# A change to a kernel

A Trainium2 kernel in raw Bass. Each change is traced through the code before it is run; then its result is given, and at the end why.

## The inputs

From the reference program:

~~~python
D_MODEL = 1024
BATCH = 1
SEQ = 1024
DEPTH = 1
D_PLE = 256
GLA_HEADS = 4
GLA_DK = 64
GLA_DV = 128
GLA_KEY = GLA_HEADS * GLA_DK
GLA_VAL = GLA_HEADS * GLA_DV
GLA_GATE_RANK = 16
GLA_GATE_NORM = 16.0
GLA_CHUNK = 64
POOL_WINDOWS = (2, 4, 8, 16)
POOL_GROUPS = len(POOL_WINDOWS)
POOL_WIDTH = D_MODEL - GLA_VAL
POOL_GC = POOL_WIDTH // POOL_GROUPS
D_MIX = GLA_VAL + POOL_WIDTH
D_IN = 2 * GLA_KEY + 2 * GLA_VAL + GLA_GATE_RANK + POOL_WIDTH
D_FF = ((8 * D_MODEL + 3 * 256 - 1) // (3 * 256)) * 256
EPS = 1e-6
kernel_name = "hybrid_gla_multiscale_pool_block"
_drawn_inputs = setup_inputs
def setup_inputs(seed: int = 0) -> dict:
    key = jax.random.key(seed)
    ks = jax.random.split(key, 20)
    f32 = jnp.float32
    def nrm(k, shape, fan_in):
        return jax.random.normal(k, shape, f32) * (fan_in ** -0.5)
    def gain(k, shape):
        return 1.0 + 0.02 * jax.random.normal(k, shape, f32)
    return {
        "x": jax.random.normal(ks[0], (BATCH, SEQ, D_MODEL), f32),
        "p": jax.random.normal(ks[1], (DEPTH, BATCH, SEQ, D_PLE), f32),
        "ln_mix": gain(ks[2], (DEPTH, D_MODEL)),
        "w_in": nrm(ks[3], (DEPTH, D_MODEL, D_IN), D_MODEL),
        "w_gate_lr": nrm(ks[4], (DEPTH, GLA_GATE_RANK, GLA_KEY), GLA_GATE_RANK),
        "b_gate": 0.1 * jax.random.normal(ks[5], (DEPTH, GLA_KEY), f32),
        "gla_norm": gain(ks[6], (DEPTH, GLA_DV)),
        "w_pool": nrm(ks[7], (DEPTH, POOL_GROUPS, POOL_GC, POOL_GC), POOL_GC),
        "pool_scale": gain(ks[8], (DEPTH, POOL_WIDTH)),
        "w_out": nrm(ks[9], (DEPTH, D_MIX, D_MODEL), D_MIX),
        "ln_ffn": gain(ks[10], (DEPTH, D_MODEL)),
        "w_ffn_gate": nrm(ks[11], (DEPTH, D_MODEL, D_FF), D_MODEL),
        "w_ffn_up": nrm(ks[12], (DEPTH, D_MODEL, D_FF), D_MODEL),
        "w_ffn_down": nrm(ks[13], (DEPTH, D_FF, D_MODEL), D_FF),
        "ln_ple": gain(ks[14], (DEPTH, D_MODEL)),
        "w_ple_gate": nrm(ks[15], (DEPTH, D_MODEL, D_MODEL), D_MODEL),
        "w_ple_proj": nrm(ks[16], (DEPTH, D_PLE, D_MODEL), D_PLE),
        "ln_final": gain(ks[17], (D_MODEL,)),
    }
def setup_inputs(seed=0):
    import zlib
    import numpy as np
    out = dict(_drawn_inputs(seed))
    spreads = {}
    factors = {'ln_mix': 3.132,
     'b_gate': 3.434,
     'gla_norm': 66.372,
     'pool_scale': 59.291,
     'ln_ffn': 13.971,
     'ln_ple': 200.0,
     'ln_final': 23.755,
     'w_ple_gate': 24.136,
     'p': 8.0,
     'w_ple_proj': 8.0}
    for name, (base, spread) in spreads.items():
        noise = np.random.default_rng([zlib.crc32(name.encode()), seed]).standard_normal(out[name].shape)
        drawn = base * np.exp(spread * noise) if base else spread * noise
        out[name] = __import__('jax').numpy.asarray(drawn.astype(out[name].dtype))
    for name, factor in factors.items():
        out[name] = (out[name] * factor).astype(out[name].dtype)
    return out
~~~

## The kernel

This version passes the check below. Parts that the changes do not touch are left out, as marked.

~~~python
from contextlib import ExitStack
import concourse.bass as bass
from concourse import mybir
F32 = mybir.dt.float32
F32R = mybir.dt.float32r
U32 = mybir.dt.uint32
ALU = mybir.AluOpType
ACT = mybir.ActivationFunctionType
P = 128
T = 1024
D = 1024
KT = D // P
TC = 512
NC = T // TC
C = 128
NCH = T // C
HEADS, DK, DV = 4, 64, 128
KEY, VAL = HEADS * DK, HEADS * DV
KP = KEY // P
RANK = 16
PLE = 256
FF = 2816
BW = 256
BT = BW // P
WINDOWS = (2, 4, 8, 16)
NG = len(WINDOWS)
HK = KT // 2
EW = HK * P
RING = 6
EPS = 1e-6
LEVELS = (64, 32, 16, 8, 4, 2, 1)
NEAR = len(LEVELS) - 1
GROUPS = FF // BW
KB = 1024
# ... lines 35 to 56 left out
NORM_FILLS = 2 * NC
# ... lines 58 to 62 left out
def const_rows():
    import numpy as np
    ident = np.eye(P, dtype=np.float32)
# ... lines 66 to 75 left out
def hybrid_block(nc, x_t, p_t, gains_in, w_in, w_gate_lr, b_gate, w_pool, w_out, w_ffn_gate, w_ffn_up,
                 w_ffn_down, w_ple_gate, w_ple_proj, consts, out):
    ctx = ExitStack()
    with ctx:
        A0 = 2 * KB
        B0, H0, W0, S0 = A0 + 64 * KB, A0 + 128 * KB, A0 + 160 * KB, A0 + 208 * KB
        def at(name, shape, offset, dt=F32):
            return nc.alloc_sbuf_tensor_at(name, shape, dt, offset=offset)
# ... lines 84 to 87 left out
        def operand(name, offset):
            return at(name + "_hi", [P, HK, TC], offset, F32R), at(name + "_lo", [P, HK, TC], offset + 8 * KB, F32R)
        t2_hi, t2_lo = operand("t2", A0)
        t3_hi, t3_lo = operand("t3", A0 + 16 * KB)
        t4_hi, t4_lo = operand("t4", A0 + 32 * KB)
        f12 = at("f12", [P, HK, TC], A0 + 16 * KB)
# ... lines 94 to 99 stand in the diff
        g_raw = [at(f"g_raw{s}", [P, KT * BW], A0 + o * KB) for s, o in enumerate((0, 40))]
        g_hi = [at(f"g_hi{s}", [P, KT * BW], A0 + o * KB, F32R) for s, o in enumerate((8, 24))]
        g_lo = [at(f"g_lo{s}", [P, KT * BW], A0 + o * KB, F32R) for s, o in enumerate((16, 32))]
        z = at("z", [P, 16, T], B0)
        pre = at("pre", [P, NCH, KEY], B0 + 48 * KB)
# ... lines 105 to 112 left out
        t1_hi, t1_lo = operand("t1", B0)
        t1_raw = at("t1_raw", [P, HK, TC], B0 + 8 * KB)
        b11_hi, b11_lo = operand("b11", B0 + 16 * KB)
        b21_hi, b21_lo = operand("b21", B0 + 32 * KB)
        b22_hi, b22_lo = operand("b22", B0 + 48 * KB)
# ... lines 118 to 132 left out
        raw_a = at("raw_a", [P, HK, BW], W0 + 24 * KB)
        raw_b = at("raw_b", [P, HK, BW], W0 + 28 * KB)
        raw_d = at("raw_d", [P, BT, D // 2], W0 + 12 * KB)
        s1_sum = at("s1_sum", [P, HK, P], W0 + 32 * KB)
        c_s1 = at("c_s1", [P, TC], W0 + 16 * KB)
        c_s2 = at("c_s2", [P, TC], W0 + 18 * KB)
        c_s5 = at("c_s5", [P, TC], W0 + 46 * KB)
        up_c = at("up_c", [P, T], W0 + 20 * KB)
# ... lines 141 to 154 left out
        rms_all = sm("rms_all", [P, T])
        ident = sm("ident", [P, P])
        ones = sm("ones", [P, P])
# ... lines 158 to 160 left out
        stat = sm("stat", [P, 4, KT])
# ... lines 162 to 169 left out
        last = sm("last", [P, KP, NCH])
# ... lines 171 to 173 left out
        sums = sm("sums", [P, T])
        gate_c = at("gate_c", [P, BT, T], squares_at)
# ... lines 176 to 179 left out
        class Ring:
            def __init__(self, name, first):
                self.filled, self.drained, self.first = sem(name + "_filled"), sem(name + "_drained"), first
            def bank(self, n):
                return pb[self.first + n % 4]
            def claim(self, n):
                if not isinstance(n, int) or n >= 4:
                    nc.tensor.wait_ge(self.drained, n - 3)
        def u_in(b):
            return 6 + 4 * (b - 2)
# ... lines 190 to 200 stand in the diff
        a_landed, b_landed, d_landed = sem("a_landed"), sem("b_landed"), sem("d_landed")
        ent_hi, ent_lo, sum_done = sem("ent_hi"), sem("ent_lo"), sem("sum_done")
        prod_done, copy_done, c_done = sem("prod_done"), sem("copy_done"), sem("c_done")
        t1_diff, f12_ready, t_sum, t_hi, t_lo = sem("t1_diff"), sem("f12_ready"), sem("t_sum"), sem("t_hi"), sem("t_lo")
        gate_scaled, up_scaled = sem("gate_scaled"), sem("up_scaled")
# ... lines 206 to 216 left out
        root_ready, recip_ready, diag_ready = sem("root_ready"), sem("recip_ready"), sem("diag_ready")
# ... lines 218 to 227 left out
        f_hi_done, f_lo_done, f_sq, f_sum = sem("f_hi_done"), sem("f_lo_done"), sem("f_sq"), sem("f_sum")
        gate_silu, gu_ready, gu_hi_ready, gu_lo_ready = (
            sem("gate_silu"), sem("gu_ready"), sem("gu_hi_ready"), sem("gu_lo_ready"))
# ... lines 231 to 239 left out
        OUT_AT = {out_tile(n): n for n in range(16)}
        def pair_order(n, half):
            return 4 * (n // 2) + 2 * half + n % 2
        def ple_tile(n):
            return (n // NC, n % NC) if n < 12 else (6 + n % 2, (n - 12) // 2)
        def both(c):
# ... lines 246 to 257 stand in the diff
        N_C = 4 * 2 * GROUPS
        a11, a21 = raw_a[:, :, 0:P], raw_a[:, :, P:2 * P]
# ... lines 260 to 265 stand in the diff
            return raw_d[:, :, (j % 2) * BW:(j % 2 + 1) * BW]
        def down_weights(e):
            return r_hi[e % RING][:].rearrange("p (k n) -> p k n", k=BT), r_lo[e % RING][:].rearrange("p (k n) -> p k n", k=BT)
        def f_place(m, c):
            hi, lo = {(0, 0): (b11_hi, b11_lo), (0, 1): (t1_hi, t1_lo), (1, 0): (b21_hi, b21_lo),
# ... lines 271 to 273 left out
        def _(sp):
            def load(s, n, dst, src):
                if not (isinstance(n, int) and n == 0):
                    sp.wait_ge(w_lo_ready[s], n)
                sp.dma_start(dst, src).then_inc(w_landed[s], 16)
# ... lines 279 to 306 left out
            def residual(k):
                sp.dma_start(h[:, k, :], x_t[k]).then_inc(x_back[k], 16)
            sp.wait_ge(aux.filled, FILL["o", 7] + 1)
            for k in range(KT // 2):
                residual(k)
            sp.wait_ge(o_scaled, 8)
            sp.wait_ge(aux.filled, F_MIX_END)
# ... lines 314 to 317 left out
            def matrix_half(w, i, half, dst, landed, free):
                sp.wait_ge(*free)
                sp.dma_start(dst[:], w[i][:, half * HK * BW:(half + 1) * HK * BW].rearrange("p (k n) -> p k n", k=HK)
                             ).then_inc(landed, 16)
            def down_half(i, half, free):
                sp.wait_ge(*free)
                sp.dma_start(raw_d[:], w_ffn_down[i].rearrange("p (k n) -> p k n", k=BT)[:, :, half * (D // 2):(half + 1) * (D // 2)]
# ... lines 325 to 339 stand in the diff
                sp.dma_start(g_raw[b % 2][:], w_ple_gate[b]).then_inc(g_landed[b % 2], 16)
            def proj_load(b):
                sp.dma_start(pp_raw[:], w_ple_proj[b]).then_inc(pp_landed, 16)
            sp.wait_ge(prod_done, N_PROD)
            gate_load(0)
            gate_load(1)
            sp.wait_ge(ent_lo, END + 4)
            sp.dma_start(p_raw[:], p_t.rearrange("k p t -> p k t")).then_inc(p_landed, 16)
            proj_load(0)
            for b in range(1, 4):
                if b < 3:
                    sp.wait_ge(g_lo_ready[(b + 1) % 2], 1)
                    gate_load(b + 1)
                sp.wait_ge(pp_lo_ready, b)
                proj_load(b)
            for c, normed in enumerate((y_first, y_second)):
                for k in range(KT):
                    sp.wait_ge(normed, k + 1)
                    sp.dma_start(out[k][:, both(c)], h[:, k, both(c)]).then_inc(out_stored, 16)
            sp.wait_ge(out_stored, 16 * NC * KT)
        @block.gpsimd
        def _(pool):
# ... lines 362 to 375 left out
            def windowed(g):
# ... lines 377 to 380 left out
                for d in range(g + 1):
                    sh, dst = 1 << d, window[:, d % 2, :]
# ... lines 383 to 410 left out
            for c in range(NC):
                pool.wait_ge(y_hi, c + 1)
                nc.gpsimd.tensor_tensor(mix_lo[:, HEADS:KT, both(c)], z[:, Z_U:Z_U + NG, both(c)],
                                        mix_hi[:, HEADS:KT, both(c)].bitcast(F32), ALU.subtract).then_inc(y_lo, 1)
            for b in range(NB + 1, NB + 4):
                block_lo(b)
            def entry_lo(first, q, src):
                pool.wait_ge(ent_hi, first + (q + 1))
                kts = src.shape[1]
# ... lines 420 to 442 stand in the diff
                    entry_lo(d * 18, D_FIRST + 7 + j, down_piece(j))
                matrix_lo(d * 18, D_FIRST + 9, d * 8 + 12, d * 32 + 48)
                for j in range(2):
                    entry_lo(d * 18, D_FIRST + 16 + j, down_piece(j))
# ... lines 447 to 452 left out
            def proj_lo(b):
                pool.wait_ge(pp_hi_ready, b + 1)
                nc.gpsimd.tensor_tensor(pp_lo[:], pp_raw[:], pp_hi[:].bitcast(F32), ALU.subtract).then_inc(pp_lo_ready, 1)
            gate_lo(0)
            proj_lo(0)
            pool.wait_ge(gu_ready, 2 * GROUPS)
# ... lines 459 to 462 left out
            for n in range(16):
# ... lines 464 to 467 left out
                else:
                    pool.wait_ge(e_sum, n)
                    nc.gpsimd.tensor_tensor(total, total, sq, ALU.add).then_inc(e_sum, 1)
# ... lines 471 to 473 left out
            pool.wait_ge(aux.drained, F_NORM4 + 2)
# ... lines 475 to 479 left out
        def _(act):
            def hi_weights(s, n, size, used=None):
# ... lines 482 to 484 left out
                nc.scalar.copy(w_hi[s][:, 0:size], w_raw[s][:, 0:size]).then_inc(w_hi_ready[s], 1)
            def block_hi(b):
                s, n = slot_of(b)
                used = None
                if b >= 2:
# ... lines 490 to 496 stand in the diff
                nc.scalar.activation(hi[:, m, both(c)], h[:, m, both(c)], ACT.Copy,
                                     scale=gains[:, gain, m:m + 1]).then_inc(hi_sem, 1)
            def square(n, m, c, sq_sem, sum_sem):
                if n >= 2:
# ... lines 501 to 510 left out
            nc.scalar.copy(w_hi[1][:, 0:half], w_raw[1][:, 0:half]).then_inc(first_hi, 1)
            nc.scalar.copy(w_hi[1][:, half:], w_raw[1][:, half:]).then_inc(w_hi_ready[1], 1)
# ... lines 513 to 570 left out
            def mix_hi_o(c):
                for hd in range(HEADS):
                    act.wait_ge(aux.drained, FILL["ot", 4 * c + hd] + 1)
                    nc.scalar.copy(mix_hi[:, hd, both(c)], gated[:, hd, both(c)]).then_inc(o_hi, 1)
# ... lines 575 to 588 left out
            block_hi(NB + 1)
            mix_hi_o(1)
            def entry_hi(q, src, *waits):
                for w in waits:
# ... lines 593 to 602 stand in the diff
                act.wait_ge(prod_done, prods7 + (idx + 1))
                if idx == 0:
                    act.wait_ge(c_done, c4)
                if idx == 5:
                    act.wait_ge(c_done, c4 + 1)
                dst, bank = {0: (c_s1, BANK_X), 1: (c_s5, BANK_W), 4: (c_s2, BANK_X), 5: (c_s1, BANK_V)}[idx]
                nc.scalar.copy(dst[:], bank[:]).then_inc(copy_done, 1)
            def gate_act(g2, k):
                act.wait_ge(gate_scaled, g2 + (k + 1))
                nc.scalar.activation(gate_c[:, k, :], gate_c[:, k, :], ACT.Silu).then_inc(gate_silu, 1)
# ... lines 613 to 618 stand in the diff
                act.wait_ge(proj.drained, U_OUT + n + 1)
                m, c = out_tile(n)
                hi, lo = f_place(m, c)
                if (m // HK, c) == (0, 1):
                    act.wait_ge(t1_diff, m + 1)
                    src = t1_raw[:, m, :]
                else:
# ... lines 626 to 665 stand in the diff
                        return [(prod_done, d * 14 + 14), (aux.filled, d * 16 + F_DOWN)]
                    if q < 7:
                        return [(prod_done, d * 14 + (14 + q + 1))]
                    if q < 9:
# ... lines 670 to 741 left out
                    nc.scalar.activation(h[:, m, both(c)], h[:, m, both(c)], ACT.Copy, scale=gains[:, 3, m:m + 1]
                                         ).then_inc(h_gained, 1)
            root(3, 1)
        @block.vector
# ... lines 746 to 752 stand in the diff
            def norm_diag(norm, c):
                dve.wait_ge(root_ready, 2 * norm + c + 1)
                r = stat[:, 3, 4 * c:4 * c + 4]
                V.reciprocal(r, stat[:, 1, 4 * c:4 * c + 4]).then_inc(recip_ready, 1)
                dve.wait_ge(recip_ready, 2 * norm + c + 1)
                V.tensor_tensor(sums[:, both(c)].rearrange("p (t c) -> p t c", c=P),
# ... lines 759 to 765 stand in the diff
                for c in range(NC):
                    norm_var(f0, c)
                    norm_diag(norm, c)
                    norm_take(f0, c)
                dve.wait_ge(aux.drained, f0 + NORM_FILLS)
            def lo_tile(n, m, c, gain, hi, lo, hi_sem, lo_sem):
# ... lines 772 to 775 left out
            def add_squares(n, m, c, sq_sem, sum_sem):
                dve.wait_ge(sq_sem, n + 1)
                if m == 0:
                    V.tensor_copy(sums[:, both(c)], squares[:, n % 2, :]).then_inc(sum_sem, 1)
# ... lines 780 to 866 left out
            def drain(kind, n):
# ... lines 868 to 926 left out
                else:
                    s, r, c = LEVELS[kind], n % 2, n // 2
                    dst = attn[:, r, 4 * c:4 * c + 4, :, :].rearrange("p t a (n s) -> p (t a) n s", s=2 * s)
                    dst = dst[:, :, :, s:2 * s]
# ... lines 931 to 1017 left out
            def f_feed(n):
                m, c = out_tile(n)
                hi, lo = f_place(m, c)
                dve.wait_ge(f_hi_done, n + 1)
                V.scalar_tensor_tensor(out=lo, in0=t1_raw[:, m, :] if (m // HK, c) == (0, 1) else h[:, m, both(c)],
                                       scalar=gains[:, 1, m:m + 1], in1=hi.bitcast(F32), op0=ALU.mult, op1=ALU.subtract
                                       ).then_inc(f_lo_done, 1)
                add_squares(n, m, c, f_sq, f_sum)
            for n in range(16):
                m, c = out_tile(n)
                dve.wait_ge(x_back[m], 16)
                dve.wait_ge(proj.filled, U_OUT + n + 1)
                V.tensor_tensor(h[:, m, both(c)], h[:, m, both(c)], proj.bank(U_OUT + n)[:], ALU.add
                                ).then_inc(proj.drained, 1)
                if (m // HK, c) == (0, 1):
                    dve.wait_ge(proj.drained, U_OUT + n + 1)
                    V.tensor_tensor(t1_raw[:, m, :], h[:, m, both(1)], h[:, m, both(0)], ALU.subtract
                                    ).then_inc(t1_diff, 1)
                if n:
                    f_feed(n - 1)
            f_feed(15)
# ... lines 1039 to 1053 stand in the diff
                                ).then_inc(t_lo, 1)
            def c_tile(dst, idx, prods7, c4, k):
                bank, copied, need = {0: (BANK_Y, c_s1, 1), 1: (BANK_W, c_s2, 3), 2: (BANK_X, c_s5, 3), 3: (BANK_X, c_s1, 4)}[k]
# ... lines 1057 to 1062 stand in the diff
                    c_tile(gate_c[:, 0, both(1)], 5, prods7, c4, 1)
                else:
# ... lines 1065 to 1071 stand in the diff
                    c_tile(up_c[:, both(1)], 5, prods7, c4, 1)
                else:
                    dve.wait_ge(gu_ready, g2 + 1)
# ... lines 1075 to 1084 stand in the diff
            def ffn_add(d, n, m, c):
# ... lines 1086 to 1107 stand in the diff
                for row in range(2):
# ... lines 1109 to 1122 stand in the diff
                    e_low(n - 1)
            e_low(15)
            norm_var(F_NORM3, 0)
            norm_diag(2, 0)
            norm_take(F_NORM3, 0)
            norm_var(F_NORM3, 1)
            dve.wait_ge(aux.drained, F_NORM3 + 3)
            for pair in range(8):
                ns = (2 * pair, 2 * pair + 1)
                for n in ns:
                    if n == 1:
                        norm_diag(2, 1)
                        norm_take(F_NORM3, 1)
                        dve.wait_ge(aux.drained, F_NORM3 + 4)
                    u = U_PLE + pair_order(n, 0)
                    dve.wait_ge(proj.filled, u + 1)
# ... lines 1139 to 1163 left out
        def _(pe):
            M = nc.tensor.matmul
# ... lines 1166 to 1169 left out
            def unit(n, w_h, w_l, tiles, m, x_h, x_l, c, kts=KT, ready=None):
                wh = w_h[:, 0:kts * tiles * P].rearrange("p (k n) -> p k n", k=kts)
                wl = w_l[:, 0:kts * tiles * P].rearrange("p (k n) -> p k n", k=kts)
# ... lines 1173 to 1178 left out
                i.then_inc(proj.filled, 1)
            def v_unit(n, s, j):
                wh, wl = (w[s][:].rearrange("p (k n) -> p k n", k=KT) for w in (w_hi, w_lo))
                for t in (2 * j, 2 * j + 1):
                    bank, rows = proj.bank(n)[:, (t % 2) * BW:(t % 2 + 1) * BW], slice(t * C, (t + 1) * C)
                    for k in range(KT):
# ... lines 1185 to 1191 stand in the diff
                    i = M(aux.bank(f)[:, t:t + 1], sums[:, (4 * c + t) * P:(4 * c + t + 1) * P], ones[:, 0:1],
                          start=True, stop=True)
# ... lines 1194 to 1200 stand in the diff
                f = FILL[kind, n]
                r, c = n % 2, n // 2
                rows = slice(r * DK, (r + 1) * DK)
                if kind == "o" and n == 0:
# ... lines 1205 to 1307 left out
            for b in range(2, NB):
                s, n = slot_of(b)
                pe.wait_ge(w_lo_ready[s], n + 1)
# ... lines 1311 to 1321 left out
            for b in range(4):
                s, n = slot_of(NB + b)
                pe.wait_ge(w_lo_ready[s], n + 1)
                for j in range(4):
                    u = U_OUT + 4 * b + j
                    proj.claim(u)
                    m, c = out_tile(4 * b + j)
# ... lines 1329 to 1335 stand in the diff
                wh, wl = weights(q)
                for k in range(HK):
                    if ready is not None:
# ... lines 1339 to 1366 stand in the diff
                cols = slice((m % 2) * P, (m % 2 + 1) * P)
                for k in range(BT):
                    i = split3(aux.bank(F_DOWN + n)[:], wh[:, k, cols], wl[:, k, cols], g_h[:, k, both(c)], g_l[:, k, both(c)],
                               k == 0, k == BT - 1)
                i.then_inc(aux.filled, 1)
            def down_half(d, half):
                for j in (2 * half, 2 * half + 1):
                    q = D_FIRST + 7 + 7 * half + j
# ... lines 1375 to 1382 stand in the diff
                down_half(d, 0)
                matrix(d * 18, D_FIRST + 9, d * 8 + 12)
                down_half(d, 1)
            pe.wait_ge(gu_lo_ready, 2 * GROUPS)
            for n in range(16):
                m, c = n % KT, n // KT
                if c == 0 and m % 2 == 0:
                    pe.wait_ge(ent_lo, END + m // 2 + 1)
                down_unit(GROUPS - 1, END + m // 2, n, m, c, end_hi, end_lo)
            pe.wait_ge(c_done, N_C)
            for pair in range(8):
# ... lines 1394 to 1396 left out
                for n in ns:
# ... lines 1398 to 1400 left out
                    unit(u, g_hi[s], g_lo[s], BT, m % 2, e_hi, e_lo, c,
                         ready=(lambda k: pe.wait_ge(e_lo_done, KT * n + k + 1)) if n < 2 else None)
# ... lines 1403 to 1467 left out
~~~

## The check

Each version is built for the chip and then run in the instruction-level simulator with its race detector on. The run must end, and the outputs must be finite and agree with the reference within bounds. A version can fail by a data race, a semaphore race, a deadlock, NaN or inf, wrong values, a read of memory that it has not written, or a refusal by the build. The simulator fills memory that was never written with NaN and refuses most reads of bytes that still belong to an earlier tile. The race detector takes semaphore waits and drains, with what follows from them, as order. Queue order serves between TensorE's matmuls and transposes, except in the row-tile case below; on another engine it does not order a compute instruction's write after an earlier compute instruction's read, whatever the distance. It also counts as data races, when nothing orders them, two engines on one PSUM bank and 32-partition quadrant, reads included; two matmuls from different row tiles of one tiling mode into one bank and quadrant; and two Pool instructions in which different Q7 cores both read or both write the same 16 partitions, the cores being counted from each operand's start partition. A wait on an engine's compute instruction covers its earlier compute instructions. Most reads of SBUF or PSUM bytes last written under another tensor's name are refused, padding included.

## Change 1, to the kernel above

~~~diff
--- before.py
+++ after.py
@@ -94,6 +94,9 @@
         t2_raw, t3_raw, t4_raw = (at(f"t{j}_raw", [P, HK, TC], A0 + o * KB) for j, o in ((2, 8), (3, 24), (4, 40)))
         gu_hi = at("gu_hi", [P, BT, T], A0 + 48 * KB, F32R)
         gu_lo = at("gu_lo", [P, BT, T], A0 + 56 * KB, F32R)
+        raw_a0 = at("raw_a0", [P, HK, BW], A0 + 48 * KB)
+        raw_b0 = at("raw_b0", [P, HK, BW], A0 + 52 * KB)
+        c_s50 = at("c_s50", [P, TC], A0 + 56 * KB)
         end_hi = at("end_hi", [P, BT, T], A0 + 24 * KB, F32R)
         end_lo = at("end_lo", [P, BT, T], A0 + 32 * KB, F32R)
         ple_t = at("ple_t", [P, 2, TC], A0 + 48 * KB)
@@ -190,11 +193,12 @@
         U_OUT = u_in(NB)
         U_PLE = U_OUT + 16
         F_NORM1, F_NORM2 = 0, F_MIX_END
-        F_DOWN = F_NORM2 + NORM_FILLS
+        F_DOWN = F_NORM2 + 3
         F_NORM3 = F_DOWN + 16 * GROUPS
         F_NORM4 = F_NORM3 + NORM_FILLS
         proj, aux = Ring("proj", 0), Ring("aux", 4)
         BANK_X, BANK_W, BANK_Y, BANK_V = (proj.bank(U_OUT + 12 + j) for j in range(4))
+        OPEN_X, OPEN_W, OPEN_V = (BANK_X, BANK_V), (BANK_W, aux.bank(F_NORM2 + 3)), BANK_Y
         w_landed = [sem(f"w_landed{s}") for s in range(2)]
         w_hi_ready = [sem(f"w_hi_ready{s}") for s in range(2)]
         w_lo_ready = [sem(f"w_lo_ready{s}") for s in range(2)]
@@ -246,12 +250,11 @@
             return slice(c * TC, (c + 1) * TC)
         def slot_of(b):
             return b % 2, b // 2
-        def sums_fill(f0, c):
-            return f0 + c if f0 == F_NORM2 else f0 + 2 * c
-        def spread_fill(f0, c):
-            return f0 + 2 + c if f0 == F_NORM2 else f0 + 2 * c + 1
         def first_entry(mat):
-            return 7 * mat if mat < 2 else D_FIRST + 18 * (mat // 2 - 1) + 9 * (mat % 2)
+            return D_FIRST + 18 * (mat // 2 - 1) + 9 * (mat % 2)
+        OPENING = [(0, 0), (0, 1), (0, 2), (0, 3), (1, 0), (1, 1), (1, 2), (1, 3),
+                   (0, 4), (0, 5), (0, 6), (1, 4), (1, 5), (1, 6)]
+        OPEN_AT = {key: e for e, key in enumerate(OPENING)}
         D_FIRST = 14
         END = D_FIRST + 18 * (GROUPS - 1)
         N_PROD = 7 * 2 * GROUPS
@@ -260,6 +263,9 @@
         a12, a22 = raw_b[:, :, 0:P], raw_b[:, :, P:2 * P]
         s1_at = s1_sum[:]
         SOURCE = [a11, s1_at, a12, a12, a11, a22, a21]
+        o11, o21 = raw_a0[:, :, 0:P], raw_a0[:, :, P:2 * P]
+        o12, o22 = raw_b0[:, :, 0:P], raw_b0[:, :, P:2 * P]
+        OPEN_SOURCE = [SOURCE, [o11, s1_at, o12, o12, o11, o22, o21]]
         def weights(e):
             return r_hi[e % RING][:].rearrange("p (k n) -> p k n", k=HK), r_lo[e % RING][:].rearrange("p (k n) -> p k n", k=HK)
         def down_piece(j):
@@ -325,15 +331,16 @@
                              ).then_inc(d_landed, 16)
             matrix_half(w_ffn_gate, 0, 0, raw_a, a_landed, (w_lo_ready[1], 6))
             matrix_half(w_ffn_gate, 0, 1, raw_b, b_landed, (w_lo_ready[1], 6))
-            for i in range(GROUPS):
-                if i:
-                    matrix_half(w_ffn_gate, i, 0, raw_a, a_landed, (ent_lo, first_entry(2 * i - 1) + 7))
-                    matrix_half(w_ffn_gate, i, 1, raw_b, b_landed, (ent_lo, first_entry(2 * i - 1) + 6))
-                    down_half(i - 1, 0, (ent_lo, first_entry(2 * i)) if i > 1 else (proj.filled, U_OUT + 16))
+            sp.wait_ge(ent_lo, 3)
+            matrix_half(w_ffn_up, 0, 0, raw_a0, a_landed, (proj.filled, U_OUT + 16))
+            matrix_half(w_ffn_up, 0, 1, raw_b0, b_landed, (proj.filled, U_OUT + 16))
+            for i in range(1, GROUPS):
+                matrix_half(w_ffn_gate, i, 0, raw_a, a_landed, (ent_lo, first_entry(2 * i - 1) + 7 if i > 1 else OPEN_AT[0, 6] + 1))
+                matrix_half(w_ffn_gate, i, 1, raw_b, b_landed, (ent_lo, first_entry(2 * i - 1) + 6 if i > 1 else OPEN_AT[0, 5] + 1))
+                down_half(i - 1, 0, (ent_lo, first_entry(2 * i)) if i > 1 else (proj.filled, U_OUT + 16))
                 matrix_half(w_ffn_up, i, 0, raw_a, a_landed, (ent_lo, first_entry(2 * i) + 7))
                 matrix_half(w_ffn_up, i, 1, raw_b, b_landed, (ent_lo, first_entry(2 * i) + 6))
-                if i:
-                    down_half(i - 1, 1, (ent_lo, first_entry(2 * i) + 9))
+                down_half(i - 1, 1, (ent_lo, first_entry(2 * i) + 9))
             down_half(GROUPS - 1, 0, (ent_lo, END))
             down_half(GROUPS - 1, 1, (ent_lo, END + 2))
             def gate_load(b):
@@ -420,23 +427,27 @@
                 nc.gpsimd.tensor_tensor(r_lo[q % RING][:].rearrange("p (k n) -> p k n", k=kts), src,
                                         r_hi[q % RING][:].bitcast(F32).rearrange("p (k n) -> p k n", k=kts), ALU.subtract
                                         ).then_inc(ent_lo, 1)
-            def matrix_lo(first, q, sums4, halves16):
+            def matrix_lo(first, q, sums4, halves16, source=SOURCE, end=7):
                 def lo(idx):
-                    entry_lo(first, q + idx, SOURCE[idx])
+                    entry_lo(first, q + idx, source[idx])
+                p11, _, p12, _, _, p22, p21 = source
                 lo(0)
                 pool.wait_ge(b_landed, halves16 + 16)
-                nc.gpsimd.tensor_tensor(s1_at, a21, a22, ALU.add).then_inc(sum_done, 1)
+                nc.gpsimd.tensor_tensor(s1_at, p21, p22, ALU.add).then_inc(sum_done, 1)
                 lo(1)
                 lo(2)
-                nc.gpsimd.tensor_tensor(a21, a11, a21, ALU.subtract).then_inc(sum_done, 1)
+                nc.gpsimd.tensor_tensor(p21, p11, p21, ALU.subtract).then_inc(sum_done, 1)
                 pool.wait_ge(sum_done, sums4 + 2)
-                nc.gpsimd.tensor_tensor(a11, s1_at, a11, ALU.subtract).then_inc(sum_done, 1)
+                nc.gpsimd.tensor_tensor(p11, s1_at, p11, ALU.subtract).then_inc(sum_done, 1)
                 pool.wait_ge(sum_done, sums4 + 3)
-                nc.gpsimd.tensor_tensor(a12, a12, a11, ALU.subtract).then_inc(sum_done, 1)
-                for idx in range(3, 7):
+                nc.gpsimd.tensor_tensor(p12, p12, p11, ALU.subtract).then_inc(sum_done, 1)
+                for idx in range(3, end):
                     lo(idx)
-            matrix_lo(0, 0, 0, 0)
-            matrix_lo(0, 7, 4, 16)
+            for mat in range(2):
+                matrix_lo(0, OPEN_AT[mat, 0], 4 * mat, 16 * mat, OPEN_SOURCE[mat], end=4)
+            for e in range(8, D_FIRST):
+                mat, idx = OPENING[e]
+                entry_lo(0, e, OPEN_SOURCE[mat][idx])
             with pool.Fori(0, GROUPS - 1) as d:
                 matrix_lo(d * 18, D_FIRST, d * 8 + 8, d * 32 + 32)
                 for j in range(2):
@@ -490,7 +501,7 @@
                     used = (proj.filled, {2: 4, 3: 6}.get(b, u_in(b - 1) if b < NB + 2 else U_OUT + 4 * (b - NB - 1)))
                 hi_weights(s, n, KT * (P * BLOCKS_IN[b][1] if b < NB else BW), used)
             def root(norm, c):
-                act.wait_ge(aux.drained, sums_fill((F_NORM1, F_NORM2, F_NORM3, F_NORM4)[norm], c) + 1)
+                act.wait_ge(aux.drained, (F_NORM1, F_NORM2, F_NORM3, F_NORM4)[norm] + 2 * c + 1)
                 nc.scalar.activation(stat[:, 1, 4 * c:4 * c + 4], stat[:, 0, 4 * c:4 * c + 4], ACT.Sqrt
                                      ).then_inc(root_ready, 1)
             def hi_tile(m, c, gain, hi, hi_sem):
@@ -593,10 +604,10 @@
                     act.wait_ge(*w)
                 kts = src.shape[1]
                 nc.scalar.copy(r_hi[q % RING][:].rearrange("p (k n) -> p k n", k=kts), src).then_inc(ent_hi, 1)
-            def matrix_hi(q, idx, sums4, halves16, *waits):
+            def matrix_hi(q, idx, sums4, halves16, *waits, source=SOURCE):
                 ready = [(a_landed, halves16 + 16), (sum_done, sums4 + 1), (b_landed, halves16 + 16), (sum_done, sums4 + 4),
                          (sum_done, sums4 + 3), (b_landed, halves16 + 16), (sum_done, sums4 + 2)][idx]
-                entry_hi(q, SOURCE[idx], ready, *waits)
+                entry_hi(q, source[idx], ready, *waits)
             def product_copy(idx, prods7, c4):
                 if idx not in (0, 1, 4, 5):
                     return
@@ -613,6 +624,17 @@
             def gu_high(g2, k, hi):
                 act.wait_ge(gu_ready, g2 + (k + 1))
                 nc.scalar.copy(hi[:, k, :], gate_c[:, k, :]).then_inc(gu_hi_ready, 1)
+            def opening_hi(e, *waits):
+                mat, idx = OPENING[e]
+                matrix_hi(e, idx, 4 * mat, 16 * mat, *waits, source=OPEN_SOURCE[mat])
+            def opening_copy(p, dst, bank, *waits):
+                act.wait_ge(prod_done, p + 1)
+                for w in waits:
+                    act.wait_ge(*w)
+                nc.scalar.copy(dst[:], bank[:]).then_inc(copy_done, 1)
+            def sum_high(hi, raw, k, nth):
+                act.wait_ge(t_sum, 3 * k + nth)
+                nc.scalar.copy(hi[:, k, :], raw[:, k, :]).then_inc(t_hi, 1)
             for n in range(16):
                 if n in (4, 8):
                     block_hi(NB + 1 + n // 4)
@@ -626,40 +648,49 @@
                     src = h[:, m, both(c)]
                 nc.scalar.activation(hi, src, ACT.Copy, scale=gains[:, 1, m:m + 1]).then_inc(f_hi_done, 1)
                 square(n, m, c, f_sq, f_sum)
-                if n == 12:
-                    matrix_hi(0, 0, 0, 0, (proj.filled, U_OUT + 12))
-                if n in (13, 14):
-                    matrix_hi(n - 12, n - 12, 0, 0)
+                if n in (12, 13, 14):
+                    opening_hi(n - 12, (proj.filled, U_OUT + 12))
             act.wait_ge(proj.filled, U_OUT + 16)
             for k in range(HK):
                 nc.scalar.activation(f12[:, k, :], h[:, k, both(1)], ACT.Copy, scale=gains[:, 1, k:k + 1]
                                      ).then_inc(f12_ready, 1)
-            matrix_hi(3, 3, 0, 0, (w_lo_ready[0], 7))
-            matrix_hi(4, 4, 0, 0)
+            opening_hi(3, (w_lo_ready[0], 7))
+            opening_copy(0, c_s1, OPEN_X[0])
+            opening_hi(4)
+            opening_copy(1, c_s5, OPEN_W[0])
+            sum_high(t2_hi, t2_raw, 0, 2)
+            opening_hi(5)
+            opening_hi(6, (prod_done, 1))
+            sum_high(t2_hi, t2_raw, 1, 2)
+            sum_high(t2_hi, t2_raw, 2, 2)
+            opening_copy(4, c_s1, OPEN_X[1], (c_done, 1))
+            sum_high(t2_hi, t2_raw, 3, 2)
+            opening_copy(5, c_s50, OPEN_W[1])
+            opening_hi(7, (prod_done, 2))
+            opening_hi(8, (prod_done, 3))
             for k in range(HK):
-                act.wait_ge(t_sum, 3 * k + 2)
-                nc.scalar.copy(t2_hi[:, k, :], t2_raw[:, k, :]).then_inc(t_hi, 1)
-            matrix_hi(5, 5, 0, 0)
-            product_copy(0, 0, 0)
-            matrix_hi(6, 6, 0, 0, (prod_done, 1))
+                sum_high(t4_hi, t4_raw, k, 3)
+            opening_hi(9, (prod_done, 4))
+            act.wait_ge(aux.drained, F_NORM2 + 1)
+            nc.scalar.activation(stat[:, 1, :], stat[:, 0, :], ACT.Sqrt).then_inc(root_ready, 2)
             for k in range(HK):
-                act.wait_ge(t_sum, 3 * k + 3)
-                nc.scalar.copy(t4_hi[:, k, :], t4_raw[:, k, :]).then_inc(t_hi, 1)
-            product_copy(1, 0, 0)
-            matrix_hi(7, 0, 4, 16, (prod_done, 2))
-            for k in range(HK):
-                nc.scalar.copy(t3_hi[:, k, :], t3_raw[:, k, :]).then_inc(t_hi, 1)
-            root(1, 0)
-            root(1, 1)
-            for k in range(3, 14):
-                e = k + 5
+                sum_high(t3_hi, t3_raw, k, 1)
+            for p in range(5, 14):
+                e = p + 5
                 if e < D_FIRST:
-                    matrix_hi(e, e - 7, 4, 16, (prod_done, e - 5))
+                    opening_hi(e, (prod_done, e - 5))
                 else:
                     matrix_hi(e, e - D_FIRST, 8, 32, (prod_done, e - 5))
-                product_copy(k % 7, 7 * (k // 7), 4 * (k // 7))
-                if k in (8, 9):
-                    gate_act(0, k - 8)
+                if p == 8:
+                    opening_copy(p, c_s2, OPEN_X[0])
+                if p == 9:
+                    opening_copy(p, c_s1, OPEN_V, (c_done, 2))
+                if p == 11:
+                    opening_copy(p, c_s2, OPEN_X[1], (c_done, 3))
+                if p == 12:
+                    opening_copy(p, c_s1, OPEN_V, (c_done, 5))
+            for tile in range(BT):
+                gate_act(0, tile)
             def ffn_steps(d, last=False):
                 def released(q):
                     if q < 0:
@@ -746,7 +777,7 @@
         def _(dve):
             V = nc.vector
             def norm_var(f0, c):
-                f = sums_fill(f0, c)
+                f = f0 + 2 * c
                 dve.wait_ge(aux.filled, f + 1)
                 V.tensor_scalar(stat[:, 0, 4 * c:4 * c + 4], aux.bank(f)[:, 0:4], 1.0 / D, EPS, ALU.mult, ALU.add
                                 ).then_inc(aux.drained, 1)
@@ -759,7 +790,7 @@
                                 ident[:].unsqueeze(1).broadcast_to([P, 4, P]),
                                 r.unsqueeze(2).broadcast_to([P, 4, P]), ALU.mult).then_inc(diag_ready, 1)
             def norm_take(f0, c):
-                f = spread_fill(f0, c)
+                f = f0 + 2 * c + 1
                 dve.wait_ge(aux.filled, f + 1)
                 V.tensor_copy(rms_all[:, both(c)], aux.bank(f)[:]).then_inc(aux.drained, 1)
             def norm_stats(f0, norm):
@@ -1039,15 +1070,13 @@
             def sum_tile(out, h_at, k, in1, op):
                 V.scalar_tensor_tensor(out=out, in0=h_at, scalar=gains[:, 1, k:k + 1], in1=in1, op0=ALU.mult, op1=op
                                        ).then_inc(t_sum, 1)
-            for k in range(HK):
+            def sum_tiles(k):
                 dve.wait_ge(f12_ready, k + 1)
                 sum_tile(t3_raw[:, k, :], h[:, HK + k, both(1)], HK + k, f12[:, k, :], ALU.subtract)
                 dve.wait_ge(t_sum, 3 * k + 1)
                 sum_tile(t2_raw[:, k, :], h[:, k, both(0)], k, t3_raw[:, k, :], ALU.add)
                 dve.wait_ge(t_sum, 3 * k + 2)
                 sum_tile(t4_raw[:, k, :], h[:, HK + k, both(0)], HK + k, t2_raw[:, k, :], ALU.subtract)
-            norm_var(F_NORM2, 0)
-            norm_var(F_NORM2, 1)
             def sum_low(n, raw, hi, lo, k):
                 dve.wait_ge(t_hi, n + 1)
                 V.tensor_tensor(lo[:, k, :], raw[:, k, :], hi[:, k, :].bitcast(F32), ALU.subtract
@@ -1057,6 +1086,18 @@
                 dve.wait_ge(prod_done, prods7 + idx)
                 dve.wait_ge(copy_done, c4 + need)
                 V.tensor_tensor(dst, copied[:], bank[:], ALU.add).then_inc(c_done, 1)
+            def opening_tile(dst, mat, idx, copies, copied, bank):
+                dve.wait_ge(prod_done, OPEN_AT[mat, idx] + 1)
+                dve.wait_ge(copy_done, copies)
+                V.tensor_tensor(dst, copied[:], bank[:], ALU.add).then_inc(c_done, 1)
+            def gate_scale(g2, row):
+                V.tensor_tensor(gate_c[:, row, :], gate_c[:, row, :], rms_all[:], ALU.mult).then_inc(gate_scaled, 1)
+            def up_scale(g2, row):
+                V.tensor_tensor(up_c[:], up_c[:], rms_all[:], ALU.mult).then_inc(up_scaled, 1)
+            def up_gate(g2, row):
+                dve.wait_ge(up_scaled, g2 + (row + 1))
+                dve.wait_ge(gate_silu, g2 + (row + 1))
+                V.tensor_tensor(gate_c[:, row, :], gate_c[:, row, :], up_c[:], ALU.mult).then_inc(gu_ready, 1)
             def gate_row(g2, prods7, c4, row):
                 if row == 0:
                     c_tile(gate_c[:, 0, both(0)], 3, prods7, c4, 0)
@@ -1065,7 +1106,7 @@
                     c_tile(gate_c[:, 1, both(1)], 7, prods7, c4, 2)
                     c_tile(gate_c[:, 1, both(0)], 7, prods7, c4, 3)
                 dve.wait_ge(c_done, c4 + (2 * row + 2))
-                V.tensor_tensor(gate_c[:, row, :], gate_c[:, row, :], rms_all[:], ALU.mult).then_inc(gate_scaled, 1)
+                gate_scale(g2, row)
             def up_row(g2, prods7, c4, row):
                 if row == 0:
                     c_tile(up_c[:, both(0)], 3, prods7, c4, 0)
@@ -1075,10 +1116,7 @@
                     c_tile(up_c[:, both(1)], 7, prods7, c4, 2)
                     c_tile(up_c[:, both(0)], 7, prods7, c4, 3)
                 dve.wait_ge(c_done, c4 + (2 * row + 2))
-                V.tensor_tensor(up_c[:], up_c[:], rms_all[:], ALU.mult).then_inc(up_scaled, 1)
-                dve.wait_ge(up_scaled, g2 + (row + 1))
-                dve.wait_ge(gate_silu, g2 + (row + 1))
-                V.tensor_tensor(gate_c[:, row, :], gate_c[:, row, :], up_c[:], ALU.mult).then_inc(gu_ready, 1)
+                up_scale(g2, row)
             def gu_low(g2, k, hi, lo):
                 dve.wait_ge(gu_hi_ready, g2 + (k + 1))
                 V.tensor_tensor(lo[:, k, :], gate_c[:, k, :], hi[:, k, :].bitcast(F32), ALU.subtract).then_inc(gu_lo_ready, 1)
@@ -1086,22 +1124,45 @@
                 dve.wait_ge(aux.filled, d * 16 + (F_DOWN + n + 1))
                 V.tensor_tensor(h[:, m, both(c)], h[:, m, both(c)], aux.bank(F_DOWN + n)[:], ALU.add
                                 ).then_inc(aux.drained, 1)
+            for k in range(3):
+                sum_tiles(k)
+            opening_tile(gate_c[:, 0, both(0)], 0, 2, 1, c_s1, BANK_Y)
+            sum_tiles(3)
             for k in range(HK):
                 sum_low(k, t2_raw, t2_hi, t2_lo, k)
+            dve.wait_ge(aux.filled, F_NORM2 + 1)
+            V.tensor_scalar(stat[:, 0, :], aux.bank(F_NORM2)[:, 0:KT], 1.0 / D, EPS, ALU.mult, ALU.add).then_inc(aux.drained, 1)
+            opening_tile(up_c[:, both(0)], 1, 2, 3, c_s1, BANK_Y)
             for k in range(HK):
                 sum_low(HK + k, t4_raw, t4_hi, t4_lo, k)
-            norm_diag(1, 0)
-            norm_diag(1, 1)
             for k in range(HK):
                 sum_low(2 * HK + k, t3_raw, t3_hi, t3_lo, k)
-            norm_take(F_NORM2, 0)
-            norm_take(F_NORM2, 1)
-            dve.wait_ge(aux.drained, F_NORM2 + NORM_FILLS)
+            dve.wait_ge(root_ready, 4)
+            V.reciprocal(stat[:, 3, :], stat[:, 1, :]).then_inc(recip_ready, 2)
+            dve.wait_ge(recip_ready, 4)
+            V.tensor_tensor(sums[:].rearrange("p (t c) -> p t c", c=P), ident[:].unsqueeze(1).broadcast_to([P, KT, P]),
+                            stat[:, 3, :].unsqueeze(2).broadcast_to([P, KT, P]), ALU.mult).then_inc(diag_ready, 2)
+            opening_tile(gate_c[:, 0, both(1)], 0, 4, 5, c_s2, OPEN_W[0])
+            for c in range(NC):
+                dve.wait_ge(aux.filled, F_NORM2 + 2 + c)
+                V.tensor_copy(rms_all[:, both(c)], aux.bank(F_NORM2 + 1 + c)[:]).then_inc(aux.drained, 1)
+            opening_tile(gate_c[:, 1, both(1)], 0, 6, 5, c_s5, OPEN_X[0])
+            opening_tile(gate_c[:, 1, both(0)], 0, 6, 6, c_s1, OPEN_X[0])
+            dve.wait_ge(aux.drained, F_DOWN)
+            dve.wait_ge(c_done, 5)
             for row in range(2):
-                gate_row(0, 0, 0, row)
-            for row in range(2):
-                up_row(0, 7, 4, row)
-            with dve.Fori(0, GROUPS - 1) as d:
+                gate_scale(0, row)
+            opening_tile(up_c[:, both(1)], 1, 4, 7, c_s2, OPEN_W[1])
+            dve.wait_ge(c_done, 6)
+            up_scale(0, 0)
+            up_gate(0, 0)
+            dve.wait_ge(gu_ready, 1)
+            opening_tile(up_c[:, both(1)], 1, 6, 7, c_s50, OPEN_X[1])
+            opening_tile(up_c[:, both(0)], 1, 6, 8, c_s1, OPEN_X[1])
+            dve.wait_ge(c_done, 8)
+            up_scale(0, 1)
+            up_gate(0, 1)
+            def ffn_group(d, last=False):
                 for k in range(BT):
                     gu_low(d * 2, k, gu_hi, gu_lo)
                 dve.wait_ge(gu_lo_ready, d * 2 + 2)
@@ -1109,14 +1170,20 @@
                     gate_row(d * 2 + 2, d * 14 + 14, d * 8 + 8, row)
                 for n in range(8):
                     ffn_add(d, n, n // 4 * 2 + n % 4 // 2, n % 2)
-                for row in range(2):
-                    up_row(d * 2 + 2, d * 14 + 21, d * 8 + 12, row)
+                up_row(d * 2 + 2, d * 14 + 21, d * 8 + 12, 0)
+                up_gate(d * 2 + 2, 0)
+                up_row(d * 2 + 2, d * 14 + 21, d * 8 + 12, 1)
                 for n in range(8, 16):
                     ffn_add(d, n, n // 4 * 2 + n % 4 // 2, n % 2)
+                    if n == 9:
+                        up_gate(d * 2 + 2, 1)
+                    if last and n in (11, 13):
+                        gu_low(2 * GROUPS - 2, (n - 11) // 2, end_hi, end_lo)
+            with dve.Fori(0, GROUPS - 2) as d:
+                ffn_group(d)
+            ffn_group(GROUPS - 2, last=True)
             def e_low(n):
                 lo_tile(n, n % KT, n // KT, 2, e_hi, e_lo, e_hi_done, e_lo_done)
-            for k in range(BT):
-                gu_low(2 * GROUPS - 2, k, end_hi, end_lo)
             for n in range(16):
                 ffn_add(GROUPS - 1, n, n % KT, n // KT)
                 if n:
@@ -1185,7 +1252,7 @@
                         i = split3(bank, a_hi[:, k, rows], a_lo[:, k, rows], wh[:, k, :], wl[:, k, :], k == 0, k == KT - 1)
                 i.then_inc(proj.filled, 1)
             def token_sums(f0, c, ready):
-                f = sums_fill(f0, c)
+                f = f0 + 2 * c
                 pe.wait_ge(*ready)
                 aux.claim(f)
                 for t in range(4):
@@ -1194,7 +1261,7 @@
                 i.then_inc(aux.filled, 1)
             def spread_rms(f0, norm, c):
                 pe.wait_ge(diag_ready, 2 * norm + c + 1)
-                f = spread_fill(f0, c)
+                f = f0 + 2 * c + 1
                 aux.claim(f)
                 M(aux.bank(f)[:], ones[:], sums[:, both(c)], start=True, stop=True).then_inc(aux.filled, 1)
             def fill(kind, n):
@@ -1329,7 +1396,7 @@
                     unit(u, w_hi[s], w_lo[s], BT, m % 2, mix_hi, mix_lo, c, ready=mix_ready(c) if b == 0 and m == 0 else None)
                     if b == 0:
                         fills_after(NB, j)
-            def product(idx, q, lo_wait, waits, bank, x_h, x_l, start, stop, ready=None):
+            def product(idx, q, lo_wait, waits, bank, x_h, x_l, start, ready=None):
                 pe.wait_ge(ent_lo, lo_wait)
                 for w in waits:
                     pe.wait_ge(*w)
@@ -1339,28 +1406,40 @@
                         pe.wait_ge(*ready(k))
                     M(bank[:], wh[:, k, :], x_h[:, k, :], start=start and k == 0, stop=False, skip_group_check=True)
                     M(bank[:], wh[:, k, :], x_l[:, k, :], start=False, stop=False, skip_group_check=True)
-                    i = M(bank[:], wl[:, k, :], x_h[:, k, :], start=False, stop=stop and k == HK - 1, skip_group_check=True)
+                    i = M(bank[:], wl[:, k, :], x_h[:, k, :], start=False, stop=k == HK - 1, skip_group_check=True)
                 i.then_inc(prod_done, 1)
-            def matrix(d18, q, c4, first=False):
-                opening = [[(proj.drained, U_OUT + 13)], [(proj.drained, U_OUT + 14)], [(proj.drained, U_OUT + 15)], [], [],
-                           [(proj.drained, U_OUT + 16)], []]
+            operands = [(b11_hi, b11_lo), (t1_hi, t1_lo), (b21_hi, b21_lo), (b22_hi, b22_lo), (t2_hi, t2_lo), (t4_hi, t4_lo),
+                        (t3_hi, t3_lo)]
+            def matrix(d18, q, c4):
                 hazards = [[(c_done, c4)], [], [], [(copy_done, c4 + 2)], [(copy_done, c4 + 1)], [], [(copy_done, c4 + 3)]]
-                fed = [lambda k: (f_lo_done, OUT_AT[k, 0] + 1), lambda k: (f_lo_done, OUT_AT[k, 1] + 1),
-                       lambda k: (f_lo_done, OUT_AT[HK + k, 0] + 1), lambda k: (f_lo_done, OUT_AT[HK + k, 1] + 1),
-                       lambda k: (t_lo, k + 1), lambda k: (t_lo, HK + k + 1), lambda k: (t_lo, 2 * HK + k + 1)]
-                plan = [(BANK_X, b11_hi, b11_lo, True, True), (BANK_W, t1_hi, t1_lo, True, True),
-                        (BANK_Y, b21_hi, b21_lo, True, True), (BANK_W, b22_hi, b22_lo, False, True),
-                        (BANK_X, t2_hi, t2_lo, False, True), (BANK_V, t4_hi, t4_lo, True, True),
-                        (BANK_X, t3_hi, t3_lo, False, True)]
-                for idx, (bank, x_h, x_l, start, stop) in enumerate(plan):
-                    product(idx, q + idx, d18 + (q + idx + 1), (opening[idx] if first else []) + hazards[idx], bank, x_h, x_l,
-                            start, stop, fed[idx] if first else None)
-                    if first and idx == 3:
-                        token_sums(F_NORM2, 0, (f_sum, 15))
-                        token_sums(F_NORM2, 1, (f_sum, 16))
-                    if first and idx == 6:
-                        spread_rms(F_NORM2, 1, 0)
-                        spread_rms(F_NORM2, 1, 1)
+                banks = [BANK_X, BANK_W, BANK_Y, BANK_W, BANK_X, BANK_V, BANK_X]
+                for idx in range(7):
+                    product(idx, q + idx, d18 + (q + idx + 1), hazards[idx], banks[idx], *operands[idx], idx in (0, 1, 2, 5))
+            def opening_matrices():
+                hazards = {(0, 0): [(proj.drained, U_OUT + 13)], (0, 1): [(proj.drained, U_OUT + 14)],
+                           (0, 2): [(proj.drained, U_OUT + 15)], (0, 3): [(copy_done, 2)],
+                           (1, 0): [(proj.drained, U_OUT + 16)], (1, 1): [(aux.drained, F_NORM2)], (1, 2): [(c_done, 1)],
+                           (1, 3): [(copy_done, 4)], (0, 4): [(copy_done, 1)], (0, 5): [(c_done, 2)], (0, 6): [(copy_done, 5)],
+                           (1, 4): [(copy_done, 3)], (1, 5): [(copy_done, 6)], (1, 6): [(copy_done, 7)]}
+                fed = {(0, 0): lambda k: (f_lo_done, OUT_AT[k, 0] + 1), (0, 1): lambda k: (f_lo_done, OUT_AT[k, 1] + 1),
+                       (0, 2): lambda k: (f_lo_done, OUT_AT[HK + k, 0] + 1), (0, 3): lambda k: (f_lo_done, OUT_AT[HK + k, 1] + 1),
+                       (0, 4): lambda k: (t_lo, k + 1), (0, 5): lambda k: (t_lo, HK + k + 1),
+                       (0, 6): lambda k: (t_lo, 2 * HK + k + 1)}
+                for e, (mat, idx) in enumerate(OPENING):
+                    bank = [OPEN_X[mat], OPEN_W[mat], BANK_Y, OPEN_W[mat], OPEN_X[mat], OPEN_V, OPEN_X[mat]][idx]
+                    product(idx, e, e + 1, hazards[mat, idx], bank, *operands[idx], idx in (0, 1, 2, 5), fed.get((mat, idx)))
+                    if (mat, idx) == (1, 0):
+                        pe.wait_ge(f_sum, 16)
+                        aux.claim(F_NORM2)
+                        for t in range(KT):
+                            i = M(aux.bank(F_NORM2)[:, t:t + 1], sums[:, t * P:(t + 1) * P], ones[:, 0:1], start=True, stop=True)
+                        i.then_inc(aux.filled, 1)
+                    if (mat, idx) == (0, 6):
+                        pe.wait_ge(diag_ready, 4)
+                        for c in range(NC):
+                            aux.claim(F_NORM2 + 1 + c)
+                            M(aux.bank(F_NORM2 + 1 + c)[:], ones[:], sums[:, both(c)], start=True, stop=True
+                              ).then_inc(aux.filled, 1)
             def down_unit(d, q, n, m, c, g_h, g_l):
                 pe.wait_ge(aux.drained, d * 16 + (F_DOWN + n - 3))
                 wh, wl = down_weights(q)
@@ -1375,8 +1454,7 @@
                     pe.wait_ge(ent_lo, d * 18 + (q + 1))
                     for n in range(4 * j, 4 * j + 4):
                         down_unit(d, q, n, 2 * j + n % 4 // 2, n % 2, gu_hi, gu_lo)
-            matrix(0, 0, 0, first=True)
-            matrix(0, 7, 4)
+            opening_matrices()
             with pe.Fori(0, GROUPS - 1) as d:
                 matrix(d * 18, D_FIRST, d * 8 + 8)
                 pe.wait_ge(gu_lo_ready, d * 2 + 2)
~~~

### Trace

1. The diff, in order.
 - Adds `raw_a0`, `raw_b0`, `c_s50` at A0+48, 52 and 56 KB, over `gu_hi`/`gu_lo`.
 - `F_DOWN` becomes `F_NORM2 + 3`. `OPEN_X`, `OPEN_W`, `OPEN_V` name banks, one of them an aux bank.
 - `OPENING` interleaves the 14 entries of the first two matrices. SP loads the first up matrix into the new buffers.
 - Pool: `matrix_lo` takes `source` and `end`. ACT: new opening order of entries, copies, `t_hi` and one square root.
 - DVE: sum tiles, opening tiles, merged statistics, split `up_gate`, and end lows moved into the last group.
 - PE: `opening_matrices` replaces two `matrix` calls.

2. Sizes: `raw_a0` is 4·256·4 = 4 KB, `raw_b0` 4 KB and `c_s50` 2 KB, so they cover A0+48 to 58 KB. SP waits `(proj.filled, U_OUT + 16)` before loading, and ACT makes the same wait before writing `c_s50`, so output-projection reads are over. Could `gu_hi` overwrite weights still being read? ACT passes `(sum_done, 9)` for entry 15, and that Pool sum follows `entry_lo` 13 in Pool order. The wait covers Pool's reads. `gu_lo` follows DVE's `c_done` 8 wait, which covers the read of `c_s50`.

3. Load semaphores: `a_landed` runs 16, 32, 48. The second load waits `ent_lo` 3, which follows both first landings. The third loads wait `ent_lo` 11 and 10, after the last reads of a21 and a22. Entry 12 waits `b_landed` 32, already established through `sum_done` 8. No ambiguity arises.

4. Pool sums: does mat 1 overwrite `s1_at` early? Pool waited for `sum_done` 3, the last reader, and `entry_lo(1)` came earlier, after ACT's read. Closed. Ring reuse: entries 6, 7, 8, 9 wait `prod_done` 1, 2, 3, 4, and entry 10 waits 5. Each frees the slot six entries back.

5. Copies in order are products 0, 1, 4, 5, 8, 9, 11, 12, giving `copy_done` 1 to 8. PE hazards: (0,3) waits 2, (1,3) 4, (0,4) 1, (0,6) 5, (1,4) 3, (1,5) 6, (1,6) 7. Each names the copy of the bank being extended or restarted. `BANK_Y` is restarted at (1,2) after `c_done` 1 and at (0,5) after `c_done` 2. The tiles read the right pairs: (0,4) takes `c_s2` with W, and (0,6) takes `c_s5` and `c_s1` with X. `c_s1` rewrites wait `c_done` 1, 2 and 5; the `c_s2` rewrite waits 3.

6. Aux ring: one sums fill and two spreads give three fills and three drains, matching `F_DOWN`. `OPEN_W[1]` shares the bank of down fill 0. Its last read is `c_done` 6, and the next matrix waits `c_done` 8 before any down unit. Root, reciprocal and diag counters each rise by 2 to 4, which later norms expect.

7. Early `gate_c` write over `squares`: does DVE's own read in `add_squares(15)` precede it in an ordered way? `sum_tiles` waits on `t_sum`, a DVE counter, and those waits cover earlier DVE instructions. Closed.

8. The `t2` operand: `operand("t2", A0)` puts `t2_lo` at A0+8 KB, and `t2_raw` is also at A0+8 KB. `sum_low` therefore writes in place over `t2_raw[:, k, :]`. Another reader of that slice is DVE's third sum, `sum_tile(t4_raw[:, k, :], ..., t2_raw[:, k, :], ALU.subtract)`, which increments `t_sum` to 3k+3. What orders this read before the overwrite on the same engine?
 - k = 0: the read is `t_sum` 3. `sum_tiles(1)` waits `t_sum` 4, which covers it.
 - k = 2: the read is `t_sum` 9. `sum_tiles(3)` waits 10, which covers it.
 - k = 3: the read is `t_sum` 12. After it DVE runs `sum_low(0..3, t2_raw, ...)`, whose only waits are `t_hi` 1, 2, 3, 4.

9. `t_hi` 4 comes from `sum_high(t2_hi, t2_raw, 3, 2)`, which waits `t_sum` 3·3+2 = 11. Before it ACT waited for `prod_done` 5 and `c_done` 1. Product 4 depends on `ent_lo` 5 and `proj.drained`, and product 3 on `copy_done` 2, which ACT now issues before any t2 high. `c_done` 1 precedes `sum_tiles(3)` on DVE. None follows `t_sum` 12.

10. Is this hole old? Previously both `norm_var` calls stood before the t2 lows. They waited for an aux fill that PE issued after product 3, which waited `copy_done` 2. ACT made that copy after the t4 highs, which waited `t_sum` 12. That chain covered the read. The change moves the aux wait behind the t2 lows and the copy ahead of the highs, so the chain is gone.

11. Could the DVE pipeline supply the order? The Trainium skill's VectorE page says its DRAIN is a start-to-start gap and not a data-visibility fence. The check states that queue order off TensorE does not order a write after an earlier read, whatever the distance. The three intervening lows thus do not help.

12. Remaining places. Opening progress: ACT's `c_done` 1 wait comes after the t2 highs for k ≤ 2, and DVE reaches tile (0,2) after those sums, so there is no cycle. In the last group DVE blocks after n = 11 with 12 drained, so PE can fill n = 15 (it needs 12). The printed lines show no deadlock there; ACT's surrounding steps are left out. `up_c` reuse is guarded by `gu_ready` 1 and by the next group's `gu_hi_ready` wait.

13. The counts, banks and values hold up. The one fault is the unordered pair on `t2_raw[:, 3, :]`: the read by the t4 sum and the write by `sum_low(3, ...)`. It is missing on every schedule, because no semaphore path exists, and it lies early in the feed-forward opening. The forecast is a report of a data race.

Verdict before the run: it fails with a data race (chance of passing: 7 in 100).

### Result

The version passed the check. It also gave the right result on a Trainium2 chip.

## Why change 1 passed

A near version failed with a semaphore race:

~~~text
SemaphoreRace: SP (I-220) increments semaphore 110:a_landed from 16 to 32 and is not ordered after Activation (I-995)'s wait for it >= 16, which can be met by SP (I-216) (incremented it to 16) and also by this update: on hardware the wait may pass after either.
~~~

From that version to this one:

~~~diff
--- before.py
+++ after.py
@@ -332,4 +332,5 @@
             matrix_half(w_ffn_gate, 0, 0, raw_a, a_landed, (w_lo_ready[1], 6))
             matrix_half(w_ffn_gate, 0, 1, raw_b, b_landed, (w_lo_ready[1], 6))
+            sp.wait_ge(ent_lo, 3)
             matrix_half(w_ffn_up, 0, 0, raw_a0, a_landed, (proj.filled, U_OUT + 16))
             matrix_half(w_ffn_up, 0, 1, raw_b0, b_landed, (proj.filled, U_OUT + 16))
~~~

The rule, from the message: an increment that could also meet an earlier wait must be ordered after it, or after the increments that the wait counted. ACT's `opening_hi(0)` waits for `a_landed` at 16. The second matrix now has its own buffers, so its loads no longer need the first matrix's entries finished. Their own wait, `(proj.filled, U_OUT + 16)`, orders them only after PE's output projection, which awaits neither ACT's nor Pool's landing waits. That was the near version: SP raises `a_landed` from 16 to 32, ordered neither after ACT's wait nor after the first load's increment.

`sp.wait_ge(ent_lo, 3)` closes it. The third `ent_lo` is Pool's `entry_lo` for entry 2. It follows `ent_hi` 3, hence ACT's waits for `a_landed` 16 at entry 0 and `b_landed` 16 at entry 2, and also Pool's own `b_landed` wait. ACT's later wait for `b_landed` 16, at `(0, 5)`, repeats one already passed. The third loads wait for `ent_lo` 11 and 10, after entries 4 and 6 have taken mat 1's landings.

On `t2_raw[:, 3, :]`, the t4 sum's read and `sum_low(3, ...)`'s write have no semaphore path found in the printed lines. The run reported no race. What spares that pair is not established.

The trace in hindsight. Steps 8 to 11 made the verdict, and step 13 called the race "missing on every schedule". The recount agrees with their numbers: the t4 sum raises `t_sum` to 12, ACT's last t2 high waits for 11, and the old `norm_var` path is gone. The false part is the certainty that this absent path must be reported; the check reported nothing. No printed line shows which order or exemption applies, so this part cannot be corrected further. The chip's right result shows no harm there in that run, but proves no ordering.

Step 3 visited the place the near version broke: "The second load waits `ent_lo` 3, which follows both first landings." Its conclusion is right, and being ordered after the landings is enough; ACT's and Pool's waits have passed too, which the chain `ent_lo` 3, `ent_hi` 3, entries 0 and 2 shows. It did not say that `(proj.filled, U_OUT + 16)` gives no such order.

To carry over. When a change gives a second load its own buffer but keeps the landing semaphore, check that the issuing queue is ordered after the first load's landing or after every consumer's wait for the first count, and not only after the new buffer is free.
